# A change to a kernel

A Trainium2 kernel in raw Bass. Each change is traced through the code before it is run; then its result is given, and at the end why.

## The inputs

From the reference program:

~~~python
D_MODEL = 1024
BATCH = 1
SEQ = 1024
DEPTH = 2
DEC_BATCH = 8
DEC_SEQ = 4
PAST_LEN = 512
PAGE_SIZE = 128
MIX_W = D_MODEL
A_W = MIX_W // 2
B_W = MIX_W // 2
C_W = MIX_W // 2
ATT_W = MIX_W // 2
CHUNK = 128
A_GROUPS = A_W // CHUNK
A_GROUP_W = A_W // A_GROUPS
CONV_W = 3
POOL_WINDOWS = (2, 4, 8, 16)
C_GROUPS = len(POOL_WINDOWS)
C_GROUP_W = C_W // C_GROUPS
POOL_HIST = max(POOL_WINDOWS) - 1
HEAD_DIM = 64
N_HEADS = ATT_W // HEAD_DIM
IDX_HEADS = 8
IDX_DIM = 64
TOPK_MAX = 256
Q_BLOCK = 128
ROPE_THETA = 500000.0
D_FF = ((8 * D_MODEL // 3 + 127) // 128) * 128
N_EVEN = (DEPTH + 1) // 2
N_ODD = DEPTH // 2
ALPHA = (2.0 * DEPTH) ** 0.25
BETA = (8.0 * DEPTH) ** -0.25
LN_EPS = 1e-5
ATT_SCALE = HEAD_DIM ** -0.5
E_U = 0
E_V = E_U + A_W
E_B = E_V + A_W
E_C = E_B + B_W
E_H = E_C + B_W
EVEN_COLS = E_H + B_W
O_P = 0
O_Q = O_P + C_W
O_K = O_Q + ATT_W
O_V = O_K + ATT_W
O_QI = O_V + ATT_W
O_KI = O_QI + IDX_HEADS * IDX_DIM
O_WI = O_KI + IDX_DIM
~~~

The reference program's inputs, by name, type and shape:

~~~text
x_prompt: float32 [1, 1024, 1024]
x_sample: float32 [8, 4, 1024]
state_b_conv: float32 [1, 8, 2, 512]
state_c_pool: float32 [1, 8, 15, 512]
cache_k: float32 [1, 40, 128, 8, 64]
cache_v: float32 [1, 40, 128, 8, 64]
cache_kidx: float32 [1, 40, 128, 64]
state_ffn_conv: float32 [2, 8, 2, 5632]
page_table: int32 [8, 4]
w_in_even: float32 [1, 1024, 2560]
a_ln_g: float32 [1, 512]
a_ln_b: float32 [1, 512]
a_ws: float32 [1, 4, 128, 128]
a_bs: float32 [1, 4, 128]
b_conv_w: float32 [1, 3, 512]
w_out_even: float32 [1, 1024, 1024]
w_in_odd: float32 [1, 1024, 2632]
c_w: float32 [1, 4, 128, 128]
c_scale: float32 [1, 512]
w_out_odd: float32 [1, 1024, 1024]
ln_mix_g: float32 [2, 1024]
ln_mix_b: float32 [2, 1024]
ffn_w_up: float32 [2, 1024, 5632]
ffn_conv_w: float32 [2, 3, 5632]
ffn_conv_b: float32 [2, 5632]
ffn_w_down: float32 [2, 2816, 1024]
ln_ffn_g: float32 [2, 1024]
ln_ffn_b: float32 [2, 1024]
~~~

## The kernel

This version passes the check below. Parts that the changes do not touch are left out, as marked.

~~~python
from contextlib import ExitStack
import concourse.bass as bass
from concourse import mybir
ALU = mybir.AluOpType
ACT = mybir.ActivationFunctionType
AXX = mybir.AxisListType.X
F32 = mybir.dt.float32
F32R = mybir.dt.float32r
BF16 = mybir.dt.bfloat16
I32 = mybir.dt.int32
U32 = mybir.dt.uint32
P = 128
NP = 1024
SEQS, DEC = 8, 4
NS = SEQS * DEC
NT = NP + NS
TC, TW = 3, 352
# ... lines 18 to 20 left out
HEADS, HD = 8, 64
IDX = 64
PAGES, PAGE = 4, 128
PAST = PAGES * PAGE
POOLED = 40
TOPK_P, TOPK_S = 256, 129
HIST = 2
EXTW = HIST + NP + SEQS * (HIST + DEC)
CW = EXTW - HIST
# ... lines 30 to 34 left out
SK = PAST + NS
IN0, OUT0 = 0, 20
UP0 = OUT0 + KD
FFN_SLABS = 2 * FC + len(BLOCKS) * KD
IN1 = UP0 + FFN_SLABS
OUT1 = IN1 + 22
UP1 = OUT1 + KD
SLABS = UP1 + FFN_SLABS
TAKEN = -3.4e38
BARRED = -3.0e38
FAR = -1.0e30
def build(nc, io):
    with ExitStack() as ctx:
        def sem(name):
            return ctx.enter_context(nc.semaphore(name))
        top = [1152]
        def at(name, shape, dt, offset):
            return nc.alloc_sbuf_tensor_at(name, shape, dt, offset=offset)
# ... lines 53 to 57 left out
        def fixed(name, shape, dt):
            t = at(name, shape, dt, top[0])
            top[0] += size(shape, dt)
            return t
        def region(start, *tensors):
            out = []
            for name, shape, dt in tensors:
                out.append(at(name, shape, dt, start))
                start += size(shape, dt)
            return out, start
        x_off = top[0]
        XH = fixed("XH", [P, KD, NT], F32R)
        xl_off = top[0]
# ... lines 71 to 83 stand in the diff
        ROW = NT * 4
        T6 = G + 16 * ROW
        W6 = (EXTW * 4 + 31) // 32 * 32
# ... lines 87 to 90 left out
        (lng, lnb), _ = region(G + 8 * ROW, ("lng", [P, 512], F32), ("lnb", [P, 512], F32))
# ... lines 92 to 96 left out
        (vst, vmv, vrs, bh), _ = region(T6 + 3 * W6, ("vst", [P, 9, 6], F32), ("vmv", [P, 9, 2], F32),
                                        ("vrs", [P, 9], F32), ("bh", [P, 4, SEQS, 2], F32))
# ... lines 99 to 110 left out
        cv = [at(f"cv{j}", [P, CW], F32, T6 + (2 + j) * W6) for j in range(2)]
# ... lines 112 to 119 left out
        (Q, K, VT, VS, KI), qi_off = region(
            G, ("Q", [P, 4, NT], F32), ("K", [P, 4, NT], F32), ("VT", [P, 8, 512], F32),
            ("VS", [NS, 512], F32), ("KI", [P, NT], F32))
        QI = at("QI", [P, 4, NT], F32, qi_off)
        E0 = qi_off + 4 * ROW
        (RC, RS, qf0, qf1, sh, cw, csc, icnt), eend = region(
            E0, ("RC", [P, NT], F32), ("RS", [P, NT], F32), ("qf0", [P, NT], F32), ("qf1", [P, NT], F32),
            ("sh", [P, NT], F32), ("cw", [P, 4, P], F32), ("csc", [P, 4], F32), ("icnt", [P, 4, 16], F32))
        assert eend <= END, (eend, END)
        qf = [qf0, qf1]
        (pe0, pe1, pe2), pe_end = region(E0, *[(f"pe{j}", [P, PEXT], F32) for j in range(3)])
# ... lines 131 to 158 stand in the diff
            return PS[:, 3 * j:3 * j + 3, 0:TW]
        def turn_bank(f):
            return PS[:, 6 + f % 2, :]
        wis = nc.dram_tensor("wi_rows", (SEQS, HEADS, DEC), F32, kind="Internal").ap()
        loaded = [sem("slab_loaded0"), sem("slab_loaded1")]
        w_hi, w_lo = sem("slab_high_split"), sem("slab_rest_split")
        mm_done = sem("slab_multiplied")
        evac_done = [sem("banks_emptied0"), sem("banks_emptied1")]
        consts_in, mix_in, x_in = sem("consts_in"), sem("mixer_params_in"), sem("x_in")
        x_hi, x_lo = sem("x_high"), sem("x_rest")
        turned, turn_evac = sem("turned"), sem("turned_emptied")
# ... lines 170 to 172 left out
        bhist, btap, bconv, bstd = sem("b_history"), sem("b_tap"), sem("b_conv"), sem("b_state")
# ... lines 174 to 176 left out
        fpar_in, ext_hist, tap, conv_done, st_done, silu_done, hmul, h_hi, h_lo = (
            sem("ffn_" + n) for n in ("params_in", "history", "tap", "conv", "state", "silu", "hidden", "hidden_high", "hidden_rest"))
        out_done = sem("outputs_written")
        fst_out = sem("ffn_state_written")
# ... lines 181 to 186 stand in the diff
        wi_out, wi_in, wt_set = sem("wi_rows_out"), sem("wi_rows_in"), sem("wi_turned")
        sconst_in, qib_zero, qib_set, pt_in = (sem(n) for n in ("sample_consts_in", "qib_cleared", "qib_set", "page_table_in"))
        kix_in = [sem("index_pages_in0"), sem("index_pages_in1")]
        sdot, srelu, ssum, ssc_set, stop_, sidx_set, sb_set = (
# ... lines 191 to 197 stand in the diff
        lg, amax, aexp, asum, anorm, atp, ate, apv, ao_hi, ao_lo = (
            sem("pa_" + n) for n in ("logits", "max", "exp", "rsum", "probs", "turned", "probs_turned", "values", "high", "rest"))
        kv_out = sem("kv_written")
        block = ctx.enter_context(nc.Block())
        def val(i, per, base):
            return base if i is None else i * per + base
# ... lines 204 to 212 left out
        def parts(row, hist=0):
            return [row[:, hist:hist + 2 * TW].rearrange("p (c t) -> p c t", c=2),
                    row[:, hist + 2 * TW:hist + NP],
                    sample_cols(row, hist, hist + DEC, DEC)]
        def bank_parts(j):
            bank = bank_set(j)
            return [bank[:, 0:2, :], bank[:, 2, 0:NP - 2 * TW],
# ... lines 220 to 227 stand in the diff
            sp.dma_start(RAW[1][:, :, :], io["slabs"][1]).then_inc(loaded[1], 16)
            def stream(first, last):
                with sp.Fori(0, (last - first) // 2) as i:
                    for j in range(2):
                        sp.wait_ge(w_hi, i * 2 + (first + j - 1))
                        sp.wait_ge(w_lo, i * 2 + (first + j - 1))
# ... lines 234 to 243 stand in the diff
                    sp.dma_start(kix[s % 2][:, g * PAGE:(g + 1) * PAGE],
                                 io["kidx"][bass.ds(pg, 1)].rearrange("a p s -> p (a s)")).then_inc(kix_in[s % 2], 16)
            for s in range(2):
                index_pages(None, s)
            with sp.Fori(0, SEQS // 2 - 1) as i:
# ... lines 249 to 270 stand in the diff
                j = n % 2
                pe.wait_ge(w_lo, val(i, per, n + 1))
                pe.wait_ge(evac_done[j], val(i, per // 2, n // 2 + 1))
                ks = list(order or range(kc))
                for k in ks:
# ... lines 276 to 282 left out
                    for c in range(TC):
                        mm = pe.matmul(bank_set(j)[:, c, :], WL[j][:, k, :], hi[:, k, c * TW:(c + 1) * TW],
# ... lines 285 to 357 left out
            for t in range(8):
                mm = pe.transpose(turn_bank(36)[:, t * HEADS:(t + 1) * HEADS], qf[1][0:HEADS, t * P:(t + 1) * P],
# ... lines 360 to 363 left out
            for g in range(4):
# ... lines 365 to 368 left out
                for c in range(TC):
                    mm = pe.matmul(bank_set(g % 2)[:, c, :], cw[:, g, :], Z[:, g, c * TW:(c + 1) * TW], start=True, stop=True)
# ... lines 371 to 374 left out
            for s in range(SEQS):
# ... lines 376 to 379 left out
                pe.matmul(o[:, g + 1, 0:NS], QIB[:, s, :], KI[:, NP:NT], start=True, stop=True).then_inc(sdot, 1)
            pe.wait_ge(srelu, 2)
            for half, cols in ((4, slice(0, PAST)), (5, slice(PAST, SK))):
                for g in range(2):
# ... lines 384 to 420 stand in the diff
                    o = PS[:, 5, 8 * c:8 * c + 8]
                    for t in range(4):
                        pe.matmul(o, VP[s % 2][:, t, c * P:(c + 1) * P], spt[:, t, 8 * c:8 * c + 8],
# ... lines 424 to 458 stand in the diff
                o = PS[64 * (h % 2):64 * (h % 2) + 64, 6 + (e // 2) % 2, 0:P]
# ... lines 460 to 465 stand in the diff
            pe.wait_ge(x_lo, 4 * KD)
            ffn(UP1, 1)
            norm_sums(4, SLABS)
        @block.scalar
        def _(act):
# ... lines 471 to 475 left out
            def split_high(n, i=None, per=0):
                j = n % 2
                act.wait_ge(loaded[j], val(i, per * 8, 16 * (n // 2 + 1)))
                act.activation(WH[j][:, :, :], RAW[j][:, :, :], ACT.Copy).then_inc(w_hi, 1)
            act.wait_ge(x_in, 16)
            for k in range(KD):
# ... lines 482 to 487 stand in the diff
                        act.wait_ge(mm_done, i * 2 + (first + j + 1))
                        if free:
                            act.wait_ge(*free(i, j))
                        act.activation(three(rows(i, j)), bank_set((first + j) % 2), func, scale=scale).then_inc(
# ... lines 492 to 617 left out
            roped_slabs(IN1 + 8, 4, HD ** -0.5)
            roped_slabs(IN1 + 12, 8)
            for n in (IN1 + 20, IN1 + 21):
# ... lines 621 to 627 stand in the diff
            act.dma_start(io["o_k"], K[:, :, :]).then_inc(kv_out, 16)
            act.dma_start(io["o_ki"], KI[0:IDX, :]).then_inc(kv_out, 16)
            act.dma_start(io["o_v"], VT[:, :, :]).then_inc(kv_out, 16)
            act.dma_start(io["o_vs"], VS[:, :]).then_inc(kv_out, 16)
            for g in range(4):
                act.wait_ge(cmm, g + 1)
                act.wait_ge(z_pre, KD * 2 + g + 1)
                act.activation(three(XH[:, g, :]), bank_set(g % 2), ACT.Copy, scale=csc[:, g:g + 1]).then_inc(c_hi, 1)
            act.wait_ge(z_pre, KD * 3)
            act.dma_start(ptab[:, :], io["ptab"]).then_inc(pt_in, 16)
# ... lines 638 to 684 stand in the diff
            act.wait_ge(pst_out, 16)
            act.wait_ge(kv_out, 64)
# ... lines 687 to 691 left out
        def _(pool):
            def split_rest(n, i=None, per=0):
                j = n % 2
                pool.wait_ge(w_hi, val(i, per, n + 1))
                pool.tensor_tensor(WL[j][:, :, :], RAW[j][:, :, :], WH[j][:, :, :].bitcast(F32),
                                   ALU.subtract).then_inc(w_lo, 1)
            def split_rests(first, count):
                with pool.Fori(0, count // 2) as i:
                    for j in range(2):
                        split_rest(first + j, i, 2)
# ... lines 702 to 707 left out
            pool.affine_select(out=wsT[:, :, :], in_=wsT[:, :, :], pattern=[[0, 4], [1, P]], compare_op=ALU.is_ge,
                               fill=0.0, base=0, channel_multiplier=-1).then_inc(masked, 1)
# ... lines 710 to 779 left out
            for g in range(4):
# ... lines 781 to 784 left out
                pool.tensor_copy(sample_cols(pe0, PH, PH + DEC, PH + DEC)[:, :, 0:PH], phist[:, g, :, :]).then_inc(phist_set, 1)
                wait_emptied(pool, n)
                pool.wait_ge(phist_set, g + 1)
# ... lines 788 to 794 stand in the diff
            pool.wait_ge(turn_evac, 39)
            pool.memset(MB[:, 0:3 * P], 0.0).then_inc(mb_early, 1)
            pool.wait_ge(mb_early, 1)
            for a in (0, 2 * P):
# ... lines 799 to 821 stand in the diff
            def turned_rows(f0, blocks, tail):
                with dve.Fori(0, 2) as i:
# ... lines 824 to 1029 left out
            for g in range(4, 8):
                dve.tensor_tensor(Z[:, g, :], XH[:, g, :].bitcast(F32), XL[:, g, :].bitcast(F32), ALU.add).then_inc(z_pre, 1)
            def blocked(dst, src, cleared, done):
                dve.wait_ge(cleared, 1)
                for h in range(HEADS):
                    half = slice(64 * (h % 2), 64 * (h % 2) + 64)
                    dve.tensor_copy(dst(half, h), src[half, h // 2, NP:NT].rearrange("p (s q) -> p s q", s=SEQS)).then_inc(done, 1)
            blocked(lambda half, h: QIB[half, :, DEC * h:DEC * h + DEC], QI, qib_zero, qib_set)
            dve.wait_ge(wi_in, 32)
            for g in range(2):
                dve.wait_ge(sdot, 4 * (g + 1))
                dve.tensor_scalar(rab[g][:, :], pair(g, SK), 0.0, wrow[:, g:g + 1], ALU.max, ALU.mult).then_inc(srelu, 1)
            dve.wait_ge(ssum, 1)
            dve.wait_ge(sconst_in, 64)
# ... lines 1044 to 1055 stand in the diff
            dve.wait_ge(sidx_set, 2)
            dve.tensor_copy(sidf[:, :], sidx[:, 0:1]).then_inc(sidx_set, 1)
            dve.wait_ge(sidx_set, 3)
# ... lines 1059 to 1118 stand in the diff
                dve.tensor_tensor(XL[:, 4 + c, NP:NT], atts[:, c, :], XH[:, 4 + c, NP:NT].bitcast(F32),
                                  ALU.subtract).then_inc(ao_lo, 1)
            projected(OUT1, None, before=True)
# ... lines 1122 to 1146 left out
        for base in (1536, 2048, 1024):
# ... lines 1148 to 1190 left out
    rep = np.zeros((NS, SEQS, HEADS, DEC), f32)
    hsum = np.zeros((4, HEADS, DEC, 2, SEQS, DEC), f32)
    cmask = np.full((SEQS, DEC, SEQS, DEC), BARRED, f32)
# ... lines 1194 to 1199 left out
    ck = a["cache_k"][0].transpose(0, 2, 3, 1).reshape(POOLED, 4, P, PAGE).transpose(0, 2, 1, 3)
# ... lines 1201 to 1207 left out
        hsum=hsum.reshape(P, 2, NS), cmask=cmask.reshape(NS, NS),
        iota=np.ascontiguousarray(np.broadcast_to(np.arange(SK, dtype=f32), (NS, SK))),
        ptab=a["page_table"].reshape(1, -1), ck=ck, cv=a["cache_v"][0].reshape(POOLED, PAGE, 512),
# ... lines 1211 to 1215 left out
    io, feed = {}, {}
# ... lines 1217 to 1219 left out
        io[name] = nc.dram_tensor("in_" + name, v.shape, mb.dt.from_np(v.dtype), kind="ExternalInput").ap()
    for name, shape in outs.items():
        io[name] = nc.dram_tensor("out_" + name, shape, mb.dt.float32, kind="ExternalOutput").ap()
# ... lines 1223 to 1243 left out
~~~

## The check

Each version is built for the chip and then run in the instruction-level simulator with its race detector on. The run must end, and the outputs must be finite and agree with the reference within bounds. A version can fail by a data race, a semaphore race, a deadlock, NaN or inf, wrong values, a read of memory that it has not written, or a refusal by the build. The simulator fills memory that was never written with NaN and refuses most reads of bytes that still belong to an earlier tile. The race detector takes semaphore waits and drains, with what follows from them, as order. Queue order serves between TensorE's matmuls and transposes, except in the row-tile case below; on another engine it does not order a compute instruction's write after an earlier compute instruction's read, whatever the distance. It also counts as data races, when nothing orders them, two engines on one PSUM bank and 32-partition quadrant, reads included; two matmuls from different row tiles of one tiling mode into one bank and quadrant; and two Pool instructions in which different Q7 cores both read or both write the same 16 partitions, the cores being counted from each operand's start partition. A wait on an engine's compute instruction covers its earlier compute instructions. Most reads of SBUF or PSUM bytes last written under another tensor's name are refused, padding included.

## Change 1, to the kernel above

~~~diff
--- before.py
+++ after.py
@@ -71,13 +71,16 @@
         XL = fixed("XL", [P, KD, NT], F32R)
         z_off = top[0]
         Z = fixed("Z", [P, KD, NT], F32)
+        raw_off = top[0]
         RAW = [fixed(f"RAW{j}", [P, KD, P], F32) for j in range(2)]
+        wh_off = top[0]
         WH = [fixed(f"WH{j}", [P, KD, P], F32R) for j in range(2)]
         WL = [fixed(f"WL{j}", [P, KD, P], F32R) for j in range(2)]
         ident = fixed("ident", [P, P], F32)
         onesd = fixed("onesd", [P, P], F32)
         lnp = fixed("lnp", [P, 4, 2, KD], F32)
         epst = fixed("epst", [P, 1], F32)
+        seed = fixed("seed", [P, 6], F32)
         wtok = fixed("wtok", [P, 9, HEADS], F32)
         G = top[0]
         END = nc.sbuf_usable_end
@@ -131,28 +134,28 @@
         assert pe_end <= E0 + 5 * ROW
         (phist, pst), _ = region(z_off + 4 * ROW, ("phist", [P, 4, SEQS, PH], F32),
                                  ("pst", [P, 4, 9, PH], F32))
-        (MB, SC, R0, R1), ie = region(E0, ("MB", [P, 36 * P], BF16), ("SC", [P, NP], F32),
-                                      ("R0", [P, NP], F32), ("R1", [P, NP], F32))
-        (m8, identb, rep, nmx, psm, prc), ie = region(
-            E0 + 9216 + 4 * 4096, ("m8", [P, 8], F32), ("identb", [P, P], BF16), ("rep", [NS, SEQS, NS], F32),
-            ("nmx", [P, 2], F32), ("psm", [P, 2], F32), ("prc", [P, 2], F32))
-        atts = at("atts", [P, 4, NS], F32, qi_off + 16384)
+        (MB, SC0, SC1, R0, R1, m8, identb, nmx, psm, prc, atts), ie = region(
+            E0, ("MB", [P, 36 * P], BF16), ("SC0", [P, NP], F32), ("SC1", [P, NP], F32), ("R0", [P, NP], F32),
+            ("R1", [P, NP], F32), ("m8", [P, 8], F32), ("identb", [P, P], BF16), ("nmx", [P, 2], F32),
+            ("psm", [P, 2], F32), ("prc", [P, 2], F32), ("atts", [P, 4, NS], F32))
         assert ie <= END, (ie, END)
-        RR = [R0, R1]
-        PR = [at(f"PR{j}", [P, NP], F32, E0 + 9216 + j * 4096) for j in range(2)]
-        PT = [at(f"PT{j}", [P, 8, P], F32, E0 + 9216 + (2 + j) * 4096) for j in range(2)]
-        (kix0, kix1, ra, rb, ssc, sbias, iota, QIB, hsum, cmask, wrow, sidx, sidf, s8), se = region(
+        SC, RR = [SC0, SC1], [R0, R1]
+        PR = [at(f"PR{j}", [P, NP], F32, wh_off + j * 4096) for j in range(2)]
+        PT = [at(f"PT{j}", [P, 8, P], F32, wh_off + (2 + j) * 4096) for j in range(2)]
+        QB = at("QB", [P, 4, SEQS, NS], F32, raw_off)
+        (sp_, spt, rep), se = region(raw_off + 4096, ("sp", [P, SK], F32), ("spt", [P, 5, NS], F32),
+                                     ("rep", [NS, SEQS, NS], F32))
+        assert se <= wh_off
+        sbias = at("sbias", [NS, SK], F32, wh_off + 3 * 4096)
+        (kix0, kix1, ra, rb, ssc, iota, QIB, hsum, cmask, wrow, sidx, sidf, s8), se = region(
             x_off + 4 * ROW, ("kix0", [P, PAST], F32), ("kix1", [P, PAST], F32), ("ra", [P, SK], F32),
-            ("rb", [P, SK], F32), ("ssc", [NS, SK], F32), ("sbias", [NS, SK], F32), ("iota", [NS, SK], F32),
+            ("rb", [P, SK], F32), ("ssc", [NS, SK], F32), ("iota", [NS, SK], F32),
             ("QIB", [P, SEQS, NS], F32), ("hsum", [P, 2, NS], F32), ("cmask", [NS, NS], F32),
             ("wrow", [P, 2], F32), ("sidx", [NS, 8], U32), ("sidf", [NS, 1], F32), ("s8", [NS, 8], F32))
         assert se <= x_off + 8 * ROW, se - x_off - 8 * ROW
         kix, rab = [kix0, kix1], [ra, rb]
-        KP = [at("KP0", [P, 4, PAST], F32, xl_off + 4 * ROW), at("KP1", [P, 4, PAST], F32, qi_off)]
-        VP = [at("VP0", [P, PAGES, 512], F32, xl_off + 4 * ROW + 8192), at("VP1", [P, PAGES, 512], F32, qi_off + 8192)]
-        (QB, sp_, spt, smx, ssm, src), _ = region(
-            E0 + 9216, ("QB", [P, 4, SEQS, NS], F32), ("sp", [P, SK], F32), ("spt", [P, 5, NS], F32),
-            ("smx", [P, 2], F32), ("ssm", [P, 2], F32), ("srcp", [P, 2], F32))
+        KP = [at(f"KP{j}", [P, 4, PAST], F32, o + 4 * ROW) for j, o in enumerate((xl_off, x_off))]
+        VP = [at(f"VP{j}", [P, PAGES, 512], F32, o + 4 * ROW + 8192) for j, o in enumerate((xl_off, x_off))]
         ptab = at("ptab", [1, SEQS * PAGES], I32, xl_off + 4 * ROW + 16384)
         PS = ctx.enter_context(nc.psum_tensor("PS", [P, 8, 512], F32))
         def bank_set(j):
@@ -181,6 +184,7 @@
         rope_in, l1_in, phist_in, phist_set, pwin, pooled, pst_set, pst_out = (
             sem(n) for n in ("rope_tables_in", "l1_params_in", "pool_history_in", "pool_history_set", "pool_window",
                              "pooled", "pool_state_set", "pool_state_written"))
+        weighted = sem("i_weighted")
         pool_zero = sem("pool_row_cleared")
         shuf, shufs, rcos, roped = (sem(n) for n in ("rope_partner", "rope_sine", "rope_cosine", "rope_done"))
         cmm, c_hi, cevac = sem("c_multiplied"), sem("c_high"), sem("c_rest")
@@ -191,7 +195,8 @@
             sem("s_" + n) for n in ("dots", "relu", "head_sums", "scores", "top", "last", "bias"))
         dot_mm, dot_relu, sc_acc, sc_barred, top_, mb_set, mb_early = (
             sem("i_" + n) for n in ("dots", "relu", "scores", "barred", "top", "bias", "causal_bias"))
-        kv_in = [sem("pages_in0"), sem("pages_in1")]
+        k_in = [sem("key_pages_in0"), sem("key_pages_in1")]
+        v_in = [sem("value_pages_in0"), sem("value_pages_in1")]
         qb_zero, qb_set = sem("qb_cleared"), sem("qb_set")
         slg, smax, sexp, ssump, snorm, stp, ste, spv, satt = (
             sem("sa_" + n) for n in ("logits", "max", "exp", "rsum", "probs", "turned", "probs_turned", "values", "out"))
@@ -220,8 +225,19 @@
                     bank[:, 2, NP - 2 * TW:TW].rearrange("p (s q) -> p s q", s=SEQS)]
         def pair(p, n, rows=P):
             return PS[0:rows, 2 * p:2 * p + 2, :].rearrange("p b t -> p (b t)")[:, 0:n]
+        def logit_pair(e):
+            return e % 2 if e >= 56 else 0
         def mask_cols(b):
             return slice(P * b * (b + 1) // 2, P * (b + 1) * (b + 2) // 2)
+        SLOTS = SEQS + 64
+        BEST = TOPK_P // 8
+        ROUNDS = 6 * BEST
+        per_slot = [3] * 8 + [3] * 8 + [2] * 8 + [3] * 8 + [4] * 24 + [1] * 8 + [0] * 9
+        start_round = [sum(per_slot[:k]) for k in range(SLOTS + 1)]
+        assert start_round[SLOTS] == ROUNDS
+        assert all(start_round[SEQS + 8 * b] >= BEST * (b - 1) for b in range(2, 8))
+        def slot_dots(k):
+            return [t for t in range(8, 48) if k < SLOTS and start_round[k] <= 4 * (t - 8) < start_round[k + 1]]
         @block.sync
         def _(sp):
             sp.dma_start(RAW[0][:, :, :], io["slabs"][0]).then_inc(loaded[0], 16)
@@ -234,10 +250,12 @@
                         sp.dma_start(RAW[j][:, :, :],
                                      io["slabs"][bass.ds(i * 2 + (first + j), 1)].rearrange("a p k n -> p (a k) n")
                                      ).then_inc(loaded[j], 16)
-            stream(2, OUT1 + 2)
+            stream(2, OUT1)
             sp.wait_ge(pt_in, 16)
+            def page_entry(s, g):
+                return bass.ds(s * PAGES + g, 1)
             def page(s, g):
-                return sp.value_load(ptab[0:1, bass.ds(s * PAGES + g, 1)], min_val=0, max_val=POOLED - 1)
+                return sp.value_load(ptab[0:1, page_entry(s, g)], min_val=0, max_val=POOLED - 1)
             def index_pages(i, s):
                 for g in range(PAGES):
                     pg = page(val(i, 2, s), g)
@@ -249,22 +267,28 @@
                 for j in range(2):
                     sp.wait_ge(sdot, i * 2 + (j + 1))
                     index_pages(i, 2 + j)
-            def kv_pages(i, s):
+            def key_pages(i, s):
                 for g in range(PAGES):
                     pg = page(val(i, 2, s), g)
                     sp.dma_start(KP[s % 2][:, :, g * PAGE:(g + 1) * PAGE],
-                                 io["ck"][bass.ds(pg, 1)].rearrange("a p c s -> p (a c) s")).then_inc(kv_in[s % 2], 16)
+                                 io["ck"][bass.ds(pg, 1)].rearrange("a p c s -> p (a c) s")).then_inc(k_in[s % 2], 16)
+            def value_pages(i, s):
+                for g in range(PAGES):
+                    pg = page(val(i, 2, s), g)
                     sp.dma_start(VP[s % 2][:, g, :],
-                                 io["cv"][bass.ds(pg, 1)].rearrange("a p c -> p (a c)")).then_inc(kv_in[s % 2], 16)
-            sp.wait_ge(cevac, 4)
-            kv_pages(None, 0)
-            sp.wait_ge(dot_mm, 48)
-            kv_pages(None, 1)
-            with sp.Fori(0, SEQS // 2 - 1) as i:
-                for j in range(2):
-                    sp.wait_ge(spv, i * 2 + (j + 1))
-                    kv_pages(i, 2 + j)
-            stream(OUT1 + 2, SLABS)
+                                 io["cv"][bass.ds(pg, 1)].rearrange("a p c -> p (a c)")).then_inc(v_in[s % 2], 16)
+            key_pages(None, 0)
+            value_pages(None, 0)
+            sp.wait_ge(sb_set, 2)
+            key_pages(None, 1)
+            value_pages(None, 1)
+            for s in range(2, SEQS):
+                sp.wait_ge(slg, s - 1)
+                key_pages(None, s)
+                sp.wait_ge(spv, s - 1)
+                value_pages(None, s)
+            sp.wait_ge(spv, SEQS)
+            stream(OUT1, SLABS)
         @block.tensor
         def _(pe):
             def slab(n, kc, hi, lo, i=None, per=0, order=None, wait_k=None):
@@ -384,37 +408,40 @@
                     mm = pe.matmul(PS[0:NS, half, 0:cols.stop - cols.start], hsum[:, g, :], rab[g][:, cols],
                                    start=(g == 0), stop=(g == 1))
             mm.then_inc(ssum, 1)
-            for t in range(48):
+            def dots(t):
                 b, h = 2 + t // 8, t % 8
                 n = P * (b + 1)
-                if t >= 2:
-                    pe.wait_ge(dot_relu, t - 1)
+                two = n > 512
+                if t >= 1 + (not two):
+                    pe.wait_ge(dot_relu, t if two else t - 1)
                 half = slice(64 * (h % 2), 64 * (h % 2) + 64)
                 for a in range(0, n, 512):
                     w = min(512, n - a)
-                    mm = pe.matmul(PS[:, 2 * (t % 2) + a // 512, 0:w], QI[half, h // 2, b * P:(b + 1) * P],
+                    bank = 2 + (a // 512 if two else t % 2)
+                    mm = pe.matmul(PS[:, bank, 0:w], QI[half, h // 2, b * P:(b + 1) * P],
                                    KI[half, a:a + w], start=True, stop=True)
                 mm.then_inc(dot_mm, 1)
-            pe.wait_ge(dot_relu, 48)
-            pe.wait_ge(qb_set, 8)
-            pe.wait_ge(sb_set, 2)
-            for s in range(SEQS):
-                pe.wait_ge(kv_in[s % 2], 128 * (s // 2 + 1))
-                if s >= 2:
-                    pe.wait_ge(sexp, s - 1)
-                lo, hi_ = PS[0:NS, 2 * (s % 2), :], PS[0:NS, 2 * (s % 2) + 1, 0:NS]
-                for o, keys, bias in ((lo, lambda c: KP[s % 2][:, c, :], sbias[:, 0:PAST]),
-                                      (hi_, lambda c: K[:, c, NP:NT], sbias[:, PAST:SK])):
+            def sample_logits(s):
+                pe.wait_ge(k_in[s % 2], 64 * (s // 2 + 1))
+                if s >= 1:
+                    pe.wait_ge(sexp, s)
+                for o, keys, bias in ((PS[0:NS, 0, :], lambda c: KP[s % 2][:, c, :], sbias[:, 0:PAST]),
+                                      (PS[0:NS, 1, 0:NS], lambda c: K[:, c, NP:NT], sbias[:, PAST:SK])):
                     for c in range(4):
                         pe.matmul(o, QB[:, c, s, :], keys(c), start=(c == 0), stop=False)
                     mm = pe.matmul(o, rep[:, s, :], bias, start=False, stop=True)
                 mm.then_inc(slg, 1)
+            def sample_turn(s):
                 pe.wait_ge(snorm, s + 1)
+                if s >= 1:
+                    pe.wait_ge(ste, 2 * s)
                 for t in range(5):
                     w = P if t < 4 else NS
                     mm = pe.transpose(PS[0:w, 4, t * NS:(t + 1) * NS], sp_[0:NS, t * P:t * P + w], ident[0:NS, 0:NS])
                 mm.then_inc(stp, 1)
+            def sample_values(s):
                 pe.wait_ge(ste, 2 * (s + 1))
+                pe.wait_ge(v_in[s % 2], 64 * (s // 2 + 1))
                 if s >= 1:
                     pe.wait_ge(satt, 2 * s)
                 for c in range(4):
@@ -424,35 +451,41 @@
                                   start=(t == 0), stop=False)
                     mm = pe.matmul(o, VS[:, c * P:(c + 1) * P], spt[0:NS, 4, 8 * c:8 * c + 8], start=False, stop=True)
                 mm.then_inc(spv, 1)
-            pe.wait_ge(mb_set, 6)
-            pe.wait_ge(mb_early, 2)
             def logits(e):
                 b, h = e // 8, e % 8
                 n = P * (b + 1)
                 half = slice(64 * (h % 2), 64 * (h % 2) + 64)
-                if e >= 2:
+                if e == 0:
+                    pe.wait_ge(sexp, SEQS)
+                    pe.wait_ge(mb_early, 2)
+                elif e <= 56:
+                    pe.wait_ge(aexp, e)
+                else:
                     pe.wait_ge(aexp, e - 1)
-                else:
-                    pe.wait_ge(sexp, SEQS)
+                if e == 57:
+                    pe.wait_ge(dot_relu, 48)
+                if b >= 2 and h == 0:
+                    pe.wait_ge(mb_set, b - 1)
                 for a in range(0, n, 512):
                     w = min(512, n - a)
-                    o = PS[:, 2 * (e % 2) + a // 512, 0:w]
+                    o = PS[:, 2 * logit_pair(e) + a // 512, 0:w]
                     pe.matmul(o, Q[half, h // 2, b * P:(b + 1) * P], K[half, h // 2, a:a + w], start=True, stop=False)
                     m = mask_cols(b)
                     mm = pe.matmul(o, identb[:, :], MB[:, m.start + a:m.start + a + w], start=False, stop=True)
                 mm.then_inc(lg, 1)
-            logits(0)
-            for e in range(64):
-                b, h = e // 8, e % 8
-                if e < 63:
-                    logits(e + 1)
+            def turn_probs(e):
+                b = e // 8
                 pe.wait_ge(anorm, e + 1)
                 if e >= 1:
                     pe.wait_ge(ate, e)
+                else:
+                    pe.wait_ge(ste, 2 * SEQS)
                 for t in range(b + 1):
                     mm = pe.transpose(PS[:, 4 + t // 4, (t % 4) * P:(t % 4 + 1) * P], PR[e % 2][:, t * P:(t + 1) * P],
                                       ident[:, :])
                 mm.then_inc(atp, 1)
+            def values(e):
+                b, h = e // 8, e % 8
                 pe.wait_ge(ate, e + 1)
                 if e >= 4 and e % 2 == 0:
                     pe.wait_ge(ao_lo, e // 2 - 1)
@@ -460,6 +493,20 @@
                 for t in range(b + 1):
                     mm = pe.matmul(o, VT[:, t, h * HD:(h + 1) * HD], PT[e % 2][:, t, :], start=(t == 0), stop=(t == b))
                 mm.then_inc(apv, 1)
+            for t in range(8):
+                dots(t)
+            pe.wait_ge(qb_set, 8)
+            pe.wait_ge(sb_set, 2)
+            pe.wait_ge(wt_set, 16)
+            for k in range(SLOTS + 1):
+                if k < SLOTS:
+                    sample_logits(k) if k < SEQS else logits(k - SEQS)
+                if k >= 1:
+                    sample_turn(k - 1) if k <= SEQS else turn_probs(k - 1 - SEQS)
+                for t in slot_dots(k):
+                    dots(t)
+                if k >= 1:
+                    sample_values(k - 1) if k <= SEQS else values(k - 1 - SEQS)
             pe.wait_ge(ao_lo, 32 + 4)
             slabs(OUT1, KD, KD, XH, XL)
             norm_sums(3, UP1)
@@ -482,6 +529,9 @@
                 act.activation(XH[:, k, :], Z[:, k, :], ACT.Copy).then_inc(x_hi, 1)
             split_high(0)
             split_high(1)
+            def split_ahead(n):
+                if n + 2 < OUT1:
+                    split_high(n + 2)
             def copied_slabs(first, count, rows, func=ACT.Copy, scale=1.0, free=None):
                 with act.Fori(0, count // 2) as i:
                     for j in range(2):
@@ -621,7 +671,6 @@
                 act.wait_ge(mm_done, n + 1)
                 act.wait_ge(roped, n - IN1 - 8 + 1)
                 act.activation(three(qf[n % 2][:, :]), bank_set(n % 2), ACT.Copy).then_inc(evac_done[n % 2], 1)
-                split_high(n + 2)
             wait_emptied(act, OUT1 - 1)
             act.dma_start(wis.rearrange("s h q -> h s q"), qf[1][0:HEADS, NP:NT].rearrange("p (s q) -> p s q", s=SEQS)).then_inc(wi_out, 16)
             act.wait_ge(roped, 15)
@@ -638,47 +687,84 @@
             for dst, name in ((iota, "iota"), (cmask, "cmask")):
                 act.dma_start(dst[:, :], io[name]).then_inc(sconst_in, 16)
             act.dma_start(hsum[:, :, :], io["hsum"]).then_inc(sconst_in, 16)
+            act.wait_ge(w_lo, OUT1)
             act.dma_start(rep[:, :, :], io["rep"]).then_inc(sconst_in, 16)
             act.dma_start(identb[:, :], io["identb"]).then_inc(wt_set, 16)
             act.wait_ge(wi_out, 16)
             for g in range(2):
                 act.dma_start(wrow[:, g:g + 1], wis[4 * g:4 * g + 4].rearrange("s h (q a) -> (s h q) a", a=1)).then_inc(wi_in, 16)
-            for t in range(48):
+            def rectified(t):
                 n = P * (3 + t // 8)
                 act.wait_ge(dot_mm, t + 1)
                 if t >= 2:
                     act.wait_ge(sc_acc, t - 1)
-                act.activation(RR[t % 2][:, 0:n], pair(t % 2, n), ACT.Relu).then_inc(dot_relu, 1)
-            for s in range(SEQS):
+                src_ = pair(1, n) if n > 512 else PS[:, 2 + t % 2, 0:n]
+                act.activation(RR[t % 2][:, 0:n], src_, ACT.Relu).then_inc(dot_relu, 1)
+            def sample_exp(s):
                 act.wait_ge(smax, s + 1)
                 if s >= 1:
                     act.wait_ge(stp, s)
-                act.activation(sp_[0:NS, :], pair(s % 2, SK, NS), ACT.Exp, bias=smx[0:NS, s % 2:s % 2 + 1],
-                               accum_out=ssm[0:NS, s % 2:s % 2 + 1]).then_inc(sexp, 1)
-            for e in range(65):
-                if e < 64:
+                act.activation(sp_[0:NS, :], pair(0, SK, NS), ACT.Exp, bias=nmx[0:NS, s % 2:s % 2 + 1],
+                               accum_out=psm[0:NS, s % 2:s % 2 + 1]).then_inc(sexp, 1)
+            def sample_norm(s):
+                act.wait_ge(ssump, s + 1)
+                act.activation(sp_[0:NS, :], sp_[0:NS, :], ACT.Copy, scale=prc[0:NS, s % 2:s % 2 + 1]).then_inc(snorm, 1)
+            def sample_turned(s):
+                act.wait_ge(stp, s + 1)
+                if s >= 1:
+                    act.wait_ge(spv, s)
+                act.activation(spt[:, 0:4, :], PS[:, 4, 0:4 * NS].rearrange("p (t r) -> p t r", t=4), ACT.Copy).then_inc(ste, 1)
+                act.activation(spt[0:NS, 4, :], PS[0:NS, 4, 4 * NS:5 * NS], ACT.Copy).then_inc(ste, 1)
+            def sample_out(s):
+                act.wait_ge(spv, s + 1)
+                for hh in range(2):
+                    half = slice(64 * hh, 64 * hh + 64)
+                    act.activation(atts[half, :, DEC * s:DEC * s + DEC],
+                                   PS[half, 5, 0:32].rearrange("p (c r) -> p c r", c=4)[:, :, 4 * hh:4 * hh + 4],
+                                   ACT.Copy).then_inc(satt, 1)
+            def exp(e):
+                n = P * (e // 8 + 1)
+                act.wait_ge(amax, e + 1)
+                if e >= 2:
+                    act.wait_ge(atp, e - 1)
+                act.activation(PR[e % 2][:, 0:n], pair(logit_pair(e), n), ACT.Exp, bias=nmx[:, e % 2:e % 2 + 1],
+                               accum_out=psm[:, e % 2:e % 2 + 1]).then_inc(aexp, 1)
+            def norm_probs(e):
+                if e < 56:
                     n = P * (e // 8 + 1)
-                    act.wait_ge(amax, e + 1)
-                    if e >= 2:
-                        act.wait_ge(atp, e - 1)
-                    elif e == 0:
-                        act.wait_ge(spv, SEQS)
-                    act.activation(PR[e % 2][:, 0:n], pair(e % 2, n), ACT.Exp, bias=nmx[:, e % 2:e % 2 + 1],
-                                   accum_out=psm[:, e % 2:e % 2 + 1]).then_inc(aexp, 1)
-                if e >= 1:
-                    d = e - 1
-                    b = d // 8
-                    act.wait_ge(atp, d + 1)
-                    if d >= 2:
-                        act.wait_ge(apv, d - 1)
-                    act.activation(PT[d % 2][:, 0:b + 1, :], pair(2, P * (b + 1)).rearrange("p (t q) -> p t q", q=P),
-                                   ACT.Copy).then_inc(ate, 1)
-                    if d % 2 == 1:
-                        act.wait_ge(apv, d + 1)
-                        c = (d % 8) // 2
-                        if d == 1:
-                            act.wait_ge(satt, 2 * SEQS)
-                        act.activation(XH[:, 4 + c, b * P:(b + 1) * P], PS[:, 6 + (d // 2) % 2, 0:P], ACT.Copy).then_inc(ao_hi, 1)
+                    act.wait_ge(asum, e + 1)
+                    act.activation(PR[e % 2][:, 0:n], PR[e % 2][:, 0:n], ACT.Copy,
+                                   scale=prc[:, e % 2:e % 2 + 1]).then_inc(anorm, 1)
+            def turned_probs(e):
+                b = e // 8
+                act.wait_ge(atp, e + 1)
+                if e >= 2:
+                    act.wait_ge(apv, e - 1)
+                else:
+                    act.wait_ge(slg, SEQS)
+                act.activation(PT[e % 2][:, 0:b + 1, :], pair(2, P * (b + 1)).rearrange("p (t q) -> p t q", q=P),
+                               ACT.Copy).then_inc(ate, 1)
+            def attended(e):
+                if e % 2 == 1:
+                    b, c = e // 8, (e % 8) // 2
+                    act.wait_ge(apv, e + 1)
+                    act.activation(XH[:, 4 + c, b * P:(b + 1) * P], PS[:, 6 + (e // 2) % 2, 0:P], ACT.Copy).then_inc(ao_hi, 1)
+            for t in range(8):
+                rectified(t)
+            for k in range(SLOTS + 1):
+                if k >= 1:
+                    sample_turned(k - 1) if k <= SEQS else turned_probs(k - 1 - SEQS)
+                for t in slot_dots(k):
+                    rectified(t)
+                if k < SLOTS:
+                    sample_exp(k) if k < SEQS else exp(k - SEQS)
+                if k >= 1:
+                    sample_out(k - 1) if k <= SEQS else attended(k - 1 - SEQS)
+                if k < SLOTS:
+                    sample_norm(k) if k < SEQS else norm_probs(k - SEQS)
+            act.wait_ge(atp, 64)
+            split_high(OUT1)
+            split_high(OUT1 + 1)
             for c in range(4):
                 act.activation(XH[:, 4 + c, NP:NT], atts[:, c, :], ACT.Copy).then_inc(ao_hi, 1)
             squares(3, OUT1)
@@ -788,7 +874,7 @@
                 pool.tensor_copy(pst[:, g, 0, :], pe0[:, NP:NP + PH])
                 pool.tensor_copy(pst[:, g, 1:9, :], sample_cols(pe0, PH, PH + DEC, PH)).then_inc(pst_set, 1)
                 split_rest(n + 2)
-            split_rests(IN1 + 6, 18)
+            split_rests(IN1 + 6, 16)
             pool.wait_ge(z_pre, KD * 3)
             pool.memset(QIB[:, :, :], 0.0).then_inc(qib_zero, 1)
             pool.wait_ge(pst_out, 16)
@@ -799,23 +885,43 @@
                 ins = pool.affine_select(out=MB[:, a:a + P], in_=MB[:, a:a + P], pattern=[[-1, P]], compare_op=ALU.is_ge,
                                          fill=FAR, base=0, channel_multiplier=1)
             ins.then_inc(mb_early, 1)
-            for b in range(2, 8):
-                pool.wait_ge(sc_acc, 8 * (b - 1))
-                diag = SC[:, b * P:(b + 1) * P]
-                pool.affine_select(out=diag, in_=diag, pattern=[[-1, P]], compare_op=ALU.is_ge,
-                                   fill=BARRED, base=0, channel_multiplier=1).then_inc(sc_barred, 1)
-            pool.wait_ge(mb_set, 6)
+            pool.wait_ge(w_lo, OUT1)
             pool.memset(QB[:, :, :, :], 0.0).then_inc(qb_zero, 1)
+            def score(t):
+                b, h = 2 + t // 8, t % 8
+                n = P * (b + 1)
+                sc, w = SC[b % 2][:, 0:n], wtok[:, b, h:h + 1]
+                pool.wait_ge(dot_relu, t + 1)
+                if h == 0:
+                    if b >= 4:
+                        pool.wait_ge(mb_set, b - 3)
+                    pool.tensor_scalar(sc, RR[t % 2][:, 0:n], w, None, ALU.mult).then_inc(sc_acc, 1)
+                else:
+                    r_ = RR[t % 2][:, 0:n]
+                    pool.tensor_scalar(r_, r_, w, None, ALU.mult).then_inc(weighted, 1)
+                    pool.wait_ge(sc_acc, t)
+                    pool.wait_ge(weighted, t - t // 8)
+                    pool.tensor_tensor(sc, sc, r_, ALU.add).then_inc(sc_acc, 1)
+                if h == 7:
+                    pool.wait_ge(sc_acc, t + 1)
+                    diag = SC[b % 2][:, b * P:(b + 1) * P]
+                    pool.affine_select(out=diag, in_=diag, pattern=[[-1, P]], compare_op=ALU.is_ge,
+                                       fill=BARRED, base=0, channel_multiplier=1).then_inc(sc_barred, 1)
+            for t in range(48):
+                score(t)
+            pool.wait_ge(apv, 64)
+            split_rest(OUT1)
+            split_rest(OUT1 + 1)
             sums(3, OUT1)
             ffn(UP1, 1)
         @block.vector
         def _(dve):
-            dve.memset(nmx[:, 0:1], 0.0).then_inc(evac_done[0], 1)
-            dve.memset(nmx[:, 1:2], 0.0).then_inc(evac_done[1], 1)
-            dve.memset(prc[:, 0:1], 0.0).then_inc(conv_done, 2)
-            dve.memset(psm[:, 0:1], 0.0).then_inc(bconv, 1)
-            dve.memset(psm[:, 1:2], 0.0).then_inc(turn_evac, 2)
-            dve.memset(prc[:, 1:2], 0.0).then_inc(roped, 2)
+            dve.memset(seed[:, 0:1], 0.0).then_inc(evac_done[0], 1)
+            dve.memset(seed[:, 1:2], 0.0).then_inc(evac_done[1], 1)
+            dve.memset(seed[:, 2:3], 0.0).then_inc(conv_done, 2)
+            dve.memset(seed[:, 3:4], 0.0).then_inc(bconv, 1)
+            dve.memset(seed[:, 4:5], 0.0).then_inc(turn_evac, 2)
+            dve.memset(seed[:, 5:6], 0.0).then_inc(roped, 2)
             for k in range(KD):
                 dve.wait_ge(x_hi, k + 1)
                 dve.tensor_tensor(XL[:, k, :], Z[:, k, :], XH[:, k, :].bitcast(F32), ALU.subtract).then_inc(x_lo, 1)
@@ -1044,12 +1150,11 @@
             dve.tensor_copy(ssc[:, 0:PAST], PS[0:NS, 4, :]).then_inc(ssc_set, 1)
             dve.tensor_tensor(ssc[:, PAST:SK], PS[0:NS, 5, 0:NS], cmask[:, :], ALU.add).then_inc(ssc_set, 1)
             dve.wait_ge(ssc_set, 2)
-            with dve.Fori(0, TOPK_S // 8) as i:
+            for r in range(TOPK_S // 8):
                 dve.max(s8[:, :], ssc[:, :]).then_inc(stop_, 1)
-                dve.wait_ge(stop_, 1)
+                dve.wait_ge(stop_, 2 * r + 1)
                 dve.match_replace(ssc[:, :], s8[:, :], ssc[:, :], TAKEN).then_inc(stop_, 1)
-                dve.wait_ge(stop_, 2)
-                dve.sem_clear(stop_)
+                dve.wait_ge(stop_, 2 * r + 2)
             dve.max(s8[:, :], ssc[:, :]).then_inc(sidx_set, 1)
             dve.wait_ge(sidx_set, 1)
             dve.max_index(sidx[:, :], s8[:, :], ssc[:, :]).then_inc(sidx_set, 1)
@@ -1059,60 +1164,56 @@
             dve.tensor_scalar(sbias[:, :], iota[:, :], sidf[:, 0:1], FAR, ALU.not_equal, ALU.mult).then_inc(sb_set, 1)
             dve.wait_ge(sb_set, 1)
             dve.scalar_tensor_tensor(sbias[:, :], ssc[:, :], TAKEN, sbias[:, :], ALU.is_gt, ALU.mult).then_inc(sb_set, 1)
-            for t in range(48):
-                b, h = 2 + t // 8, t % 8
+            blocked(lambda half, h: QB[half, h // 2, :, DEC * h:DEC * h + DEC], Q, qb_zero, qb_set)
+            def best(r):
+                b = 2 + r // BEST
                 n = P * (b + 1)
-                dve.wait_ge(dot_relu, t + 1)
-                if h == 0:
-                    if b > 2:
-                        dve.wait_ge(mb_set, b - 2)
-                    dve.tensor_scalar(SC[:, 0:n], RR[t % 2][:, 0:n], wtok[:, b, 0:1], None, ALU.mult).then_inc(sc_acc, 1)
-                else:
-                    dve.wait_ge(sc_acc, t)
-                    dve.scalar_tensor_tensor(SC[:, 0:n], RR[t % 2][:, 0:n], wtok[:, b, h:h + 1], SC[:, 0:n],
-                                             ALU.mult, ALU.add).then_inc(sc_acc, 1)
-                if h == 7:
+                sc = SC[b % 2][:, 0:n]
+                if r % BEST == 0:
                     dve.wait_ge(sc_barred, b - 1)
-                    with dve.Fori(0, TOPK_P // 8) as i:
-                        dve.max(m8[:, :], SC[:, 0:n]).then_inc(top_, 1)
-                        dve.wait_ge(top_, 1)
-                        dve.match_replace(SC[:, 0:n], m8[:, :], SC[:, 0:n], TAKEN).then_inc(top_, 1)
-                        dve.wait_ge(top_, 2)
-                        dve.sem_clear(top_)
-                    dve.tensor_scalar(MB[:, mask_cols(b)], SC[:, 0:n], TAKEN, FAR, ALU.is_gt, ALU.mult).then_inc(mb_set, 1)
-            blocked(lambda half, h: QB[half, h // 2, :, DEC * h:DEC * h + DEC], Q, qb_zero, qb_set)
-            for s in range(SEQS):
+                dve.max(m8[:, :], sc).then_inc(top_, 1)
+                dve.wait_ge(top_, 2 * r + 1)
+                dve.match_replace(sc, m8[:, :], sc, TAKEN).then_inc(top_, 1)
+                dve.wait_ge(top_, 2 * r + 2)
+                if r % BEST == BEST - 1:
+                    dve.tensor_scalar(MB[:, mask_cols(b)], sc, TAKEN, FAR, ALU.is_gt, ALU.mult).then_inc(mb_set, 1)
+            def rounds(k, part):
+                a, z = start_round[k], start_round[k + 1]
+                mid = (a + z) // 2
+                for r in range(a, mid) if part == 0 else range(mid, z):
+                    best(r)
+            def sample_max(s):
                 j = s % 2
                 dve.wait_ge(slg, s + 1)
-                dve.tensor_reduce(smx[0:NS, j:j + 1], pair(j, SK, NS), AXX, ALU.max, negate=True).then_inc(smax, 1)
+                dve.tensor_reduce(nmx[0:NS, j:j + 1], pair(0, SK, NS), AXX, ALU.max, negate=True).then_inc(smax, 1)
+            def sample_recip(s):
+                j = s % 2
                 dve.wait_ge(sexp, s + 1)
-                dve.reciprocal(src[0:NS, j:j + 1], ssm[0:NS, j:j + 1]).then_inc(ssump, 1)
-                dve.wait_ge(ssump, s + 1)
-                dve.tensor_scalar(sp_[0:NS, :], sp_[0:NS, :], src[0:NS, j:j + 1], None, ALU.mult).then_inc(snorm, 1)
-                dve.wait_ge(stp, s + 1)
-                dve.tensor_copy(spt[:, 0:4, :], PS[:, 4, 0:4 * NS].rearrange("p (t r) -> p t r", t=4)).then_inc(ste, 1)
-                dve.tensor_copy(spt[0:NS, 4, :], PS[0:NS, 4, 4 * NS:5 * NS]).then_inc(ste, 1)
-                dve.wait_ge(spv, s + 1)
-                for hh in range(2):
-                    half = slice(64 * hh, 64 * hh + 64)
-                    dve.tensor_copy(atts[half, :, DEC * s:DEC * s + DEC],
-                                    PS[half, 5, 0:32].rearrange("p (c r) -> p c r", c=4)[:, :, 4 * hh:4 * hh + 4]).then_inc(satt, 1)
+                dve.reciprocal(prc[0:NS, j:j + 1], psm[0:NS, j:j + 1]).then_inc(ssump, 1)
+            def row_max(e):
+                n, j = P * (e // 8 + 1), e % 2
+                dve.wait_ge(lg, e + 1)
+                dve.tensor_reduce(nmx[:, j:j + 1], pair(logit_pair(e), n), AXX, ALU.max, negate=True).then_inc(amax, 1)
+            def row_recip(e):
+                n, j = P * (e // 8 + 1), e % 2
+                dve.wait_ge(aexp, e + 1)
+                dve.reciprocal(prc[:, j:j + 1], psm[:, j:j + 1]).then_inc(asum, 1)
+                if e >= 56:
+                    dve.wait_ge(asum, e + 1)
+                    dve.tensor_scalar(PR[j][:, 0:n], PR[j][:, 0:n], prc[:, j:j + 1], None, ALU.mult).then_inc(anorm, 1)
             def att_rest(pr):
                 dve.wait_ge(ao_hi, pr + 1)
                 b, c = pr // 4, pr % 4
                 dve.tensor_tensor(XL[:, 4 + c, b * P:(b + 1) * P], PS[:, 6 + pr % 2, 0:P],
                                   XH[:, 4 + c, b * P:(b + 1) * P].bitcast(F32), ALU.subtract).then_inc(ao_lo, 1)
-            for e in range(64):
-                b, j = e // 8, e % 2
-                n = P * (b + 1)
-                dve.wait_ge(lg, e + 1)
-                dve.tensor_reduce(nmx[:, j:j + 1], pair(j, n), AXX, ALU.max, negate=True).then_inc(amax, 1)
+            for k in range(SLOTS):
+                e = k - SEQS
                 if e >= 3 and e % 2 == 1:
                     att_rest((e - 3) // 2)
-                dve.wait_ge(aexp, e + 1)
-                dve.reciprocal(prc[:, j:j + 1], psm[:, j:j + 1]).then_inc(asum, 1)
-                dve.wait_ge(asum, e + 1)
-                dve.tensor_scalar(PR[j][:, 0:n], PR[j][:, 0:n], prc[:, j:j + 1], None, ALU.mult).then_inc(anorm, 1)
+                rounds(k, 0)
+                sample_max(k) if k < SEQS else row_max(e)
+                rounds(k, 1)
+                sample_recip(k) if k < SEQS else row_recip(e)
             att_rest(31)
             for c in range(4):
                 dve.wait_ge(ao_hi, 32 + c + 1)
~~~

### Trace

**Step 1. The hunks, in order.**
- Layout: `raw_off`, `wh_off` and `seed` are added. SC becomes SC0/SC1. PR and PT move onto WH/WL, QB/sp/spt/rep onto RAW, `sbias` onto WL1, and KP1/VP1 onto XH rows 4-7. `atts` moves behind `prc`.
- Semaphores: `weighted` is new, and `kv_in` becomes `k_in`/`v_in`.
- Schedule: `per_slot`, `start_round`, `slot_dots` and `logit_pair` are new.
- SP: streaming stops at OUT1, key and value pages are split and unrolled, and the rest streams after `spv` 8.
- PE: dots use banks 2-3, sample and early prompt logits use banks 0-1, all interleaved by slot.
- ACT: the last two `split_high` move later.
- Pool: it takes the head-weighted sums and zeroes QB early.
- DVE: seeds move, top-k loops are unrolled, and rounds interleave with maxima.

**Step 2. Space.** QB is 4·8·32·4 = 4096 bytes; sp 2176, spt 640 and rep 1024 follow, ending at 7936 within RAW's 8192. WH+WL hold four 4096-byte tensors, exactly PR0, PR1, PT0, PT1. KP1+VP1 take 16384 of 16896. The E0 region is 9216+16384+32+256 plus three small tensors plus 512. The old one held a 1024-byte rep in place of atts, so it shrinks by 512 while `seed` adds at most about 32. The left-out layer-0 regions shift by that same amount; their totals cannot be formed.

**Step 3. Schedule constants.** `per_slot` sums to 24+24+16+24+96+8 = 192 = 6·32, with 73 entries. `start_round` at 24, 32, 40, 48, 56, 64 is 64, 88, 120, 152, 184, 192, against required 32, 64, 96, 128, 160, 192. All hold. `slot_dots` places t=8 at round 0 and t=47 at round 156, which is slot 49.

**Step 4. Can the rounds deadlock?** Slot 0: DVE `best(0)` waits `sc_barred` 1, which needs scores 0..7. PE runs `dots(0..7)` first and ACT relus them before any slot. Pool clears QB before the scores, so `blocked` on DVE passes. Middle: round 32 needs t=15, placed at round 28, so its slot is no later. ACT handles that slot's relus before `exp`, and DVE's round waits only on those. t=18 waits `sc_acc` 17, so score 16, so `mb_set` 1 (round 31). t=18 sits at round 40, whose slot starts at 39, after round 31. Last: `logits(56)` in slot 64 waits `mb_set` 6, completed by round 191 in slot 63. No cycle.

**Step 5. PE/ACT order in a slot.** PE does logits k, turn k-1, dots, values k-1. ACT does turned k-1, relus, exp k, out k-1, norm k. `logits(e)` for e from 1 to 56 needs `exp(e-1)` from the previous slot; from e=57 on it needs only `exp(e-2)`. `turn_probs(e-1)` needs `anorm` e, also previous. `values(4)` waits `ao_lo` 1: `attended(1)` is in slot e=2, `att_rest(0)` in slot e=3, and values(4) in slot e=5. This closes.

**Step 6. Banks and row tiles.** Heads alternate between rows 0-63 and 64-127. Small dots alternate banks 2 and 3 and wait for relu t-2. Wide dots (t ≥ 16) share banks 2-3 and wait `dot_relu` t, so neighbouring row tiles never overlap. `logits(e)` for e ≤ 56 waits `aexp` e on pair 0. e=57 enters pair 1 after `dot_relu` 48, and e=58 waits `aexp` 57. Banks 4 and 5: `turn_probs(0)` waits `ste` 16 and `anorm` 1. `norm_probs(0)` follows `sample_out(7)` on ACT, so bank 5 is free well before b=4.

**Step 7. Sample pages.** `key_pages(2)` waits `slg` 1 and `value_pages(2)` waits `spv` 1. At s=7 these are `slg` 6 and `spv` 6. Each batch on `k_in[j]` was consumed before the next is issued, so 64·(s//2+1) cannot be met by mixed completions. This is the hazard the Trainium skill's DMA page describes for DMAs sharing a semaphore. KP1 and VP1 overwrite kix, ra, rb, ssc, iota and hsum after `sb_set` 2. That follows `ssum` (PE reads done) and covers DVE's own reads.

**Step 8. Does dropping `cevac` expose KP0?** KP0/VP0 use XL rows 4-7. `ptab` is loaded after `z_pre` KD*3, which includes the DVE reads of those rows, and SP waits `pt_in`. `cevac` concerns the c rest, and the waits on `sdot` also precede it. `att_rest` later overwrites `ptab` at row 7, columns 928-959. By then SP's loads precede page DMAs that PE waited for through `v_in`.

**Step 9. RAW/WH/WL reuse.** Pool splits IN1+6..OUT1-1 with count 16. The last two-slab loop no longer splits OUT1 and OUT1+1. ACT waits `w_lo` OUT1 before rep, and Pool does before QB. `sbias` on WL1 is written after `sdot` and read until `slg` 8, and PT's first writes wait `slg` SEQS. SP refills RAW after `spv` 8. ACT refills WH after `atp` 64, Pool WL after `apv` 64. The new stream waits `w_hi` OUT1-1, already true, then OUT1+1, supplied by the late split. Unused `split_ahead` and `page_entry` change nothing.

**Step 10. Pool scores.** For t=1, `weighted` waits 1-0=1; for t=9, 9-1=8; for t=47, 47-5=42. Each equals the non-first heads so far. RR is reused after `sc_acc` t-1, covering the add. SC0 for b=4 waits `mb_set` 1. All operands are SBUF and start at partition 0, so each Q7 core keeps its own partitions; the skill's GPSIMD warning about cross-core reads does not bite. `wtok` is covered by the wait on `turn_evac` 39 if its evacuation is the last one counted, and by `dot_relu` back through `srelu` if DVE wrote it; its writing lines are left out.

**Step 11. Small buffers.** Is `psm` overwritten early for e ≥ 56, where ACT has no `asum` wait? `exp(e)` waits `amax` e+1, and that row_max follows reciprocal e-2. `prc` is rewritten after `aexp` e+1. For ACT norms that follows norm e-2. For DVE it follows through `atp` and `anorm`. `anorm` passes from ACT to DVE at 57, ordered by `aexp` 57. `m8` is rewritten only after `top_` 2r+2.

**Step 12. ACT reads its own `atts` at the end without waiting `satt` 16.** `norm_probs(0)` follows `sample_out(7)`. PE waits `anorm` 1 and ACT later waits `atp`. A wait on an engine's compute instruction covers its earlier compute instructions, so the read is ordered.

**Step 13. R1 now covers `csc` and `icnt` (E0+21504 on).** The ACT write with n ≥ 640 follows `dot_mm`, hence DVE's `qib_set`, presumably behind the c rest; that wait is left out. It also follows Pool's `qib_zero`, after the pooling reads.

**Step 14. `wt_set` 16.** The identb DMA gives 16. Other increments of `wt_set` cannot be seen, and the wtok copy may be counted by `turn_evac`. SP unrolls 64 page loads; no register limit for this is stated.

**Step 15. Weighing.** No printed line gives a fault. The riskiest new access is PT1 over `sbias`, closed by `act.wait_ge(slg, SEQS)`. Left-out counts and the unrolled loads keep some doubt. The forecast is a pass.

Verdict before the run: it passes the check (chance of passing: 77 in 100).

### Result

The version passed the check.

## Why change 1 passed

A near version was refused by the build:

~~~text
ValueError: I-10180: Engine Pool is invalid for TensorScalarPtr instruction. Must be DVE. A scalar_tensor_tensor runs only on the Vector engine (DVE), and the compiler refuses the program. Use nc.vector.scalar_tensor_tensor
  line 1310, in kernel: build(nc, io)
  line 765, in build: @block.gpsimd
  line 896, in _: score(t)
  line 889, in score: pool.scalar_tensor_tensor(sc, RR[t % 2][:, 0:n], w, sc, ALU.mult, ALU.add).then_inc(sc_acc, 1)
~~~

From that version to this one (the hunks that bear on the fault; 9 others are left out):

~~~diff
--- before.py
+++ after.py
@@ -184,4 +185,5 @@
             sem(n) for n in ("rope_tables_in", "l1_params_in", "pool_history_in", "pool_history_set", "pool_window",
                              "pooled", "pool_state_set", "pool_state_written"))
+        weighted = sem("i_weighted")
         pool_zero = sem("pool_row_cleared")
         shuf, shufs, rcos, roped = (sem(n) for n in ("rope_partner", "rope_sine", "rope_cosine", "rope_done"))
@@ -886,6 +898,9 @@
                     pool.tensor_scalar(sc, RR[t % 2][:, 0:n], w, None, ALU.mult).then_inc(sc_acc, 1)
                 else:
+                    r_ = RR[t % 2][:, 0:n]
+                    pool.tensor_scalar(r_, r_, w, None, ALU.mult).then_inc(weighted, 1)
                     pool.wait_ge(sc_acc, t)
-                    pool.scalar_tensor_tensor(sc, RR[t % 2][:, 0:n], w, sc, ALU.mult, ALU.add).then_inc(sc_acc, 1)
+                    pool.wait_ge(weighted, t - t // 8)
+                    pool.tensor_tensor(sc, sc, r_, ALU.add).then_inc(sc_acc, 1)
                 if h == 7:
                     pool.wait_ge(sc_acc, t + 1)
~~~

The change moves the head-weighted score sums from DVE to Pool. The easiest place to break was the form of that sum.

The near version issued `pool.scalar_tensor_tensor(sc, RR[t % 2][:, 0:n], w, sc, ALU.mult, ALU.add)`, and the build refused it: "Engine Pool is invalid for TensorScalarPtr instruction. Must be DVE". The rule that decides is the message's. The old DVE loop used `dve.scalar_tensor_tensor` legally.

The passing version writes two Pool instructions instead: `pool.tensor_scalar(r_, r_, w, None, ALU.mult)` into RR, then `pool.tensor_tensor(sc, sc, r_, ALU.add)`. All operands are in SBUF.

The split creates a read after write on Pool. `pool.wait_ge(weighted, t - t // 8)` orders it. The target is the number of non-first heads so far: 1 at t=1, 8 at t=9, 42 at t=47. `pool.wait_ge(sc_acc, t)` orders the accumulation. ACT refills an RR buffer only after `act.wait_ge(sc_acc, t - 1)`, which covers the add that read the product written there in place.

On a chip. No chip run of this version is shown, and a pass in the simulator leaves that open.

The trace in hindsight. The forecast was right. Step 10 decided it with counts and partitions, but never asked whether Pool may issue each form.

Step 9 is false twice. "Unused `split_ahead` and `page_entry`": `page` calls `page_entry(s, g)`. "OUT1-1, already true, then OUT1+1": the second wait is OUT1, also already met; OUT1+1 comes third.

Step 13 is false in "The ACT write with n ≥ 640": `csc` starts 1664 bytes into R1, column 416, so n = 512 reaches it. It also omits `cw`, which R1 overlaps from its first byte; `dot_mm` follows its PE reads.

Steps 8, 10, 13 and 14 leaned on left-out lines. The pass settles, for the simulator, the `wtok`, `wt_set` and layout doubts, and the build accepted 64 unrolled page loads.

To carry over. When a fused vector instruction moves to Pool, check that Pool may issue that form at all; if it is split in two, check the wait between the halves and the wait before the intermediate buffer is refilled.
